# Rescheduling pass over the encoder-block kernel: projection weight prefetch, attention softmax order, Strassen operand preparation and the final norm tail

A Trainium2 kernel in Tile, reviewed for correctness before it was run.

## The reference

~~~python
import jax, jax.numpy as jnp
from jax import lax
import numpy as np
D_MODEL = 1024
BATCH = 1
SEQ = 1024
DEPTH = 1
GRID_W = 64
NA_HEAD_DIM = 64
NA_WIDTH = D_MODEL // 2
NA_HEADS = NA_WIDTH // NA_HEAD_DIM
NA_KH = 8
NA_KW = 16
GLA_HEADS = 4
GLA_VAL_WIDTH = D_MODEL - NA_WIDTH
GLA_DV = GLA_VAL_WIDTH // GLA_HEADS
GLA_DK = GLA_DV // 2
GLA_KEY_WIDTH = GLA_HEADS * GLA_DK
GLA_GATE_RANK = 16
GLA_GATE_NORM = 16.0
GLA_CHUNK = 64
D_MIX = NA_WIDTH + GLA_VAL_WIDTH
D_FF = 4 * D_MODEL
IN_SPLITS = [NA_WIDTH, NA_WIDTH, NA_WIDTH,
             GLA_KEY_WIDTH, GLA_KEY_WIDTH, GLA_VAL_WIDTH, GLA_VAL_WIDTH,
             GLA_GATE_RANK, GLA_GATE_RANK]
D_IN = sum(IN_SPLITS)
EPS = 1e-6
kernel_name = "hybrid_natten_gla_encoder_block"
def rmsnorm(x, g):
    xf = x.astype(jnp.float32)
    y = xf * lax.rsqrt(jnp.mean(xf * xf, axis=-1, keepdims=True) + EPS)
    return (y * g.astype(jnp.float32)).astype(x.dtype)
def neighbourhood_attention(q, k, v, rpb):
    B, T, H, dh = q.shape
    R = T // GRID_W
    W = GRID_W
    KH = min(NA_KH, R)
    KW = NA_KW
    grid = lambda t: t.reshape(B, R, W, H, dh).transpose(0, 3, 1, 2, 4)
    qg, kg, vg = grid(q), grid(k), grid(v)
    rows = jnp.arange(R)
    row_start = jnp.clip(rows - KH // 2, 0, R - KH)
    row_idx = row_start[:, None] + jnp.arange(KH)[None, :]
    k_rows = kg[:, :, row_idx]
    v_rows = vg[:, :, row_idx]
    scores = jnp.einsum('bhrqd,bhrikd->bhrqik', qg, k_rows).astype(jnp.float32)
    scores = scores * (dh ** -0.5)
    dr_idx = row_idx - rows[:, None] + (NA_KH - 1)
    cols = jnp.arange(W)
    dc = cols[None, :] - cols[:, None]
    dc_idx = jnp.clip(dc, -(KW - 1), KW - 1) + (KW - 1)
    bias = rpb.astype(jnp.float32)[:, dr_idx[:, None, :, None], dc_idx[None, :, None, :]]
    col_start = jnp.clip(cols - KW // 2, 0, W - KW)
    in_win = (cols[None, :] >= col_start[:, None]) & (cols[None, :] < col_start[:, None] + KW)
    scores = jnp.where(in_win[None, None, None, :, None, :], scores + bias[None], -jnp.inf)
    p = jax.nn.softmax(scores.reshape(B, H, R, W, KH * W), axis=-1).reshape(B, H, R, W, KH, W)
    out = jnp.einsum('bhrqik,bhrikd->bhrqd', p.astype(v.dtype), v_rows)
    return out.transpose(0, 2, 3, 1, 4).reshape(B, T, H * dh)
def gla_chunked(q, k, v, log_a, strict):
    B, H, T, dk = q.shape
    dv = v.shape[-1]
    C = GLA_CHUNK
    N = T // C
    q = q.reshape(B, H, N, C, dk)
    k = k.reshape(B, H, N, C, dk)
    v = v.reshape(B, H, N, C, dv)
    b = jnp.cumsum(log_a.reshape(B, H, N, C, dk), axis=-2)
    q_dec = q * jnp.exp(b)
    k_inv = k * jnp.exp(-b)
    mask = jnp.tril(jnp.ones((C, C), dtype=bool), k=-1 if strict else 0)
    A = jnp.where(mask, jnp.einsum('bhnid,bhnjd->bhnij', q_dec, k_inv), 0.0)
    o_intra = jnp.einsum('bhnij,bhnje->bhnie', A, v)
    b_last = b[..., -1:, :]
    contrib = jnp.einsum('bhncd,bhnce->bhnde', k * jnp.exp(b_last - b), v)
    decay = jnp.exp(b_last[..., 0, :])
    def step(S, inp):
        g, c = inp
        return g[..., None] * S + c, S
    S0 = jnp.zeros((B, H, dk, dv), dtype=contrib.dtype)
    _, S_prev = lax.scan(step, S0, (jnp.moveaxis(decay, 2, 0), jnp.moveaxis(contrib, 2, 0)))
    S_prev = jnp.moveaxis(S_prev, 0, 2)
    o = o_intra + jnp.einsum('bhncd,bhnde->bhnce', q_dec, S_prev)
    return o.reshape(B, H, T, dv)
def bidirectional_gla(q, k, v, r, z_f, z_b, gu_f, gb_f, gu_b, gb_b, norm_g):
    B, T, _ = q.shape
    bhtd = lambda t, d: t.reshape(B, T, GLA_HEADS, d).transpose(0, 2, 1, 3)
    qh = bhtd(q, GLA_DK) * (GLA_DK ** -0.5)
    kh = bhtd(k, GLA_DK)
    vh = bhtd(v, GLA_DV)
    log_a_f = jax.nn.log_sigmoid((z_f @ gu_f + gb_f).astype(jnp.float32)) / GLA_GATE_NORM
    log_a_b = jax.nn.log_sigmoid((z_b @ gu_b + gb_b).astype(jnp.float32)) / GLA_GATE_NORM
    la_f = bhtd(log_a_f, GLA_DK)
    la_b = bhtd(log_a_b, GLA_DK)
    fwd = gla_chunked(qh, kh, vh, la_f, strict=False)
    flip = lambda t: jnp.flip(t, axis=2)
    bwd = flip(gla_chunked(flip(qh), flip(kh), flip(vh), flip(la_b), strict=True))
    o = (fwd + bwd).astype(v.dtype).transpose(0, 2, 1, 3)
    o = rmsnorm(o, norm_g) * jax.nn.silu(r.reshape(B, T, GLA_HEADS, GLA_DV))
    return o.reshape(B, T, GLA_VAL_WIDTH)
def hybrid_mixer(h, ln_g, w_in, rpb, gu_f, gb_f, gu_b, gb_b, norm_g, w_out):
    B, T, _ = h.shape
    n = rmsnorm(h, ln_g)
    proj = n @ w_in
    offsets = [int(o) for o in np.cumsum(IN_SPLITS)[:-1]]
    qa, ka, va, qg, kg, vg, rg, zf, zb = jnp.split(proj, offsets, axis=-1)
    na_heads = lambda t: t.reshape(B, T, NA_HEADS, NA_HEAD_DIM)
    y_na = neighbourhood_attention(na_heads(qa), na_heads(ka), na_heads(va), rpb)
    y_gla = bidirectional_gla(qg, kg, vg, rg, zf, zb, gu_f, gb_f, gu_b, gb_b, norm_g)
    return jnp.concatenate([y_na, y_gla], axis=-1) @ w_out
def sqrelu_mlp(h, ln_g, w1, w2):
    u = rmsnorm(h, ln_g) @ w1
    return jnp.square(jax.nn.relu(u)) @ w2
def setup_inputs(seed: int = 0) -> dict:
    key = jax.random.key(seed)
    ks = jax.random.split(key, 16)
    nrm = lambda k, shape, s: jax.random.normal(k, shape, jnp.float32) * s
    L = DEPTH
    return {
        "x": nrm(ks[0], (BATCH, SEQ, D_MODEL), 1.0),
        "ln_mix_g": 1.0 + nrm(ks[1], (L, D_MODEL), 0.02),
        "w_in": nrm(ks[2], (L, D_MODEL, D_IN), D_MODEL ** -0.5),
        "na_rpb": nrm(ks[3], (L, NA_HEADS, 2 * NA_KH - 1, 2 * NA_KW - 1), 0.02),
        "gla_gate_up_fwd": nrm(ks[4], (L, GLA_GATE_RANK, GLA_KEY_WIDTH), GLA_GATE_RANK ** -0.5),
        "gla_gate_bias_fwd": nrm(ks[5], (L, GLA_KEY_WIDTH), 0.1),
        "gla_gate_up_bwd": nrm(ks[6], (L, GLA_GATE_RANK, GLA_KEY_WIDTH), GLA_GATE_RANK ** -0.5),
        "gla_gate_bias_bwd": nrm(ks[7], (L, GLA_KEY_WIDTH), 0.1),
        "gla_norm_g": 1.0 + nrm(ks[8], (L, GLA_DV), 0.02),
        "w_out": nrm(ks[9], (L, D_MIX, D_MODEL), D_MIX ** -0.5),
        "ln_ff_g": 1.0 + nrm(ks[10], (L, D_MODEL), 0.02),
        "w_ff1": nrm(ks[11], (L, D_MODEL, D_FF), D_MODEL ** -0.5),
        "w_ff2": nrm(ks[12], (L, D_FF, D_MODEL), D_FF ** -0.5),
        "ln_final_g": 1.0 + nrm(ks[13], (D_MODEL,), 0.02),
    }
def reference(x, ln_mix_g, w_in, na_rpb, gla_gate_up_fwd, gla_gate_bias_fwd,
              gla_gate_up_bwd, gla_gate_bias_bwd, gla_norm_g, w_out,
              ln_ff_g, w_ff1, w_ff2, ln_final_g):
    h = x
    for l in range(DEPTH):
        h = h + hybrid_mixer(h, ln_mix_g[l], w_in[l], na_rpb[l],
                             gla_gate_up_fwd[l], gla_gate_bias_fwd[l],
                             gla_gate_up_bwd[l], gla_gate_bias_bwd[l],
                             gla_norm_g[l], w_out[l])
        h = h + sqrelu_mlp(h, ln_ff_g[l], w_ff1[l], w_ff2[l])
    return rmsnorm(h, ln_final_g)
_drawn_inputs = setup_inputs
def setup_inputs(seed=0):
    import zlib
    import numpy as np
    out = dict(_drawn_inputs(seed))
    spreads = {}
    factors = {'ln_mix_g': 2.951,
     'na_rpb': 41.136,
     'gla_gate_bias_fwd': 4.035,
     'gla_gate_bias_bwd': 4.263,
     'gla_norm_g': 6.445,
     'ln_ff_g': 10.278,
     'ln_final_g': 7.498}
    for name, (base, spread) in spreads.items():
        noise = np.random.default_rng([zlib.crc32(name.encode()), seed]).standard_normal(out[name].shape)
        drawn = base * np.exp(spread * noise) if base else spread * noise
        out[name] = __import__('jax').numpy.asarray(drawn.astype(out[name].dtype))
    for name, factor in factors.items():
        out[name] = (out[name] * factor).astype(out[name].dtype)
    return out
~~~

## The kernel before

This version passed the check below.

Parts that the change does not touch are left out, as marked.

~~~python
from contextlib import ExitStack
import numpy as np
import concourse.bass as bass
import concourse.tile as tile
from concourse import mybir
from concourse._compat import with_exitstack
from concourse.masks import make_identity
F32 = mybir.dt.float32
F32R = mybir.dt.float32r
U32 = mybir.dt.uint32
AF = mybir.ActivationFunctionType
ALU = mybir.AluOpType
PSUM = bass.MemoryType.PSUM
DRAM = bass.MemoryType.DRAM
P = 128
D = 1024
T = 1024
H = 512
NK = D // P
ROWS, COLS = 16, 64
NB = 8
CW = 8
NH = 8
GH = 4
CH = 64
NCH = T // CH
FF = 4096
FCH = 4
EPS = 1e-6
LNSH = 2.0 ** -44
NEG = -1.0e36
GLA_PRE = 11
GLA_MID = 7
GLA_LATE = 8
GLA_FILL = (
# ... lines 36 to 39 left out
)
FILL_ORDER = (('v', 0), ('r', 0), ('v', 1), ('r', 1), ('q', 1), ('v', 2), ('v', 3), ('r', 3), ('r', 2), ('n', 0), ('k', 0))
BLOCKS = (4, 8, 5, 9, 1, 3, 6, 7, 11, 10, 12, 16, 20, 13, 17, 21, 14, 18, 22, 15, 19, 23)
HIGH_AT = 3
SOON = 200
SOON_B = 300
SOON_W = 100
SOON_O = 100
SOON_V = 50
NA_PRE = 8
NA_LATE = 4
NA_NEXT = 1
NA_FILL = (
# ... lines 53 to 57 left out
WARM = 8
@with_exitstack
def block_kernel(ctx, tc, xT, g_mix, w_in, w_z, rpb, na_mask, gu, gb, g_gla, sel_f, sel_b,
                 rst, w_out, g_ff, w1, w2, g_fin, out):
    nc = tc.nc
    V, S, DMA, G = nc.vector, nc.scalar, nc.sync, nc.gpsimd
    L = "left"
    R = "right"
    pool = lambda name, side, bufs=1: tc.tile_pool(name=name, bufs=bufs, side=side)
    ps = ctx.enter_context(tc.tile_pool(name="ps", bufs=2, space=PSUM))
    dr = ctx.enter_context(tc.tile_pool(name="dr", bufs=1, space=DRAM))
    cst = ctx.enter_context(pool("cst", L))
    ctx.enter_context(pool("padl", L)).tile([P, 16], F32, tag="padl", name="padl")
    stg_stack = ExitStack()
    stg = stg_stack.enter_context(pool("stg", L, 2))
    ctx.enter_context(pool("padr", R)).tile([P, 24], F32, tag="padr", name="padr")
    def bank(tag, name):
        return ps.tile([P, H], F32, tag=tag, name=name)
    ident = cst.tile([P, P], F32, tag="ident", name="ident")
    make_identity(nc, ident)
    ones = cst.tile([P, P], F32, tag="ones", name="ones")
    V.memset(ones, 1.0)
    gmix = cst.tile([P, NK], F32, tag="gmix", name="gmix")
    gff = cst.tile([P, NK], F32, tag="gff", name="gff")
    gfin = cst.tile([P, NK], F32, tag="gfin", name="gfin")
    ggla = cst.tile([P, 1], F32, tag="ggla", name="ggla")
    gbs = cst.tile([P, GH], F32, tag="gbs", name="gbs")
# ... lines 85 to 87 left out
    small = cst.tile([P, 8], F32, tag="small", name="small")
# ... lines 89 to 101 left out
    PE = Ordered()
    class Fill:
        def __init__(self):
            self.gens, self.lates = [], []
        def add(self, gen, name=None):
            self.gens.append((gen, name))
        def later(self, steps, do, name):
            self.lates.append([steps, do, name])
        def step(self):
            try:
                next(self.gens[0][0])
# ... lines 113 to 127 left out
        def until(self, name):
            while any(n == name for _, n in self.gens):
                self.step()
            while any(t[2] == name for t in self.lates):
                self.lates.pop(0)[1]()
    def weights(block, eng=None):
        with tc.high_priority(offset=SOON_W):
            wf = stg.tile([P, D], F32, tag="wf", name="wf")
            load = DMA.dma_start(wf, block)
            if eng is not None:
                return split(wf, eng)
            tc.keep_in_program_order(load)
            wl = stg.tile([P, D], F32R, tag="wl", name="wl")
            tc.keep_in_program_order(S.activation(wl, wf, AF.Copy, scale=-1.0))
            tc.keep_in_program_order(G.dma_start(wl, block, accum_op=ALU.add))
            return wf, wl
    parts = {}
    def block_parts(blk):
        if not parts:
            parts[blk] = weights(w_in[blk], G)
        n = BLOCKS.index(blk) + 1
        if n < len(BLOCKS):
            parts[BLOCKS[n]] = weights(w_in[BLOCKS[n]])
        return parts.pop(blk)
    def high_part(blk):
        n = BLOCKS.index(blk) + 1
        if n < len(BLOCKS):
            wf, wl = parts[BLOCKS[n]]
            wh = stg.tile([P, D], F32R, tag="wh", name="wh")
            with tc.high_priority(offset=SOON_W):
                tc.keep_in_program_order(S.copy(wh, wf))
            parts[BLOCKS[n]] = wh, wl
    def split(wf, eng=None, steps=1):
        wh = stg.tile([P, D], F32R, tag="wh", name="wh")
        wl = stg.tile([P, D], F32R, tag="wl", name="wl")
        for i in range(steps):
            c = slice(i * D // steps, (i + 1) * D // steps)
            S.copy(wh[:, c], wf[:, c])
            (eng or V).tensor_tensor(wl[:, c], wf[:, c], wh[:, c].bitcast(F32), op=ALU.subtract)
        return wh, wl
    def product(dst, w, xh, xl, ks=range(NK), woff=0, first=True, last=True):
        wh, wl = w
        for k in ks:
# ... lines 171 to 180 left out
    def rstd_from(v, scale, wk, tag, n, tmp=None, bufs=1, y=None, split=False):
        if y is None:
            y = wk.tile([P, n], F32, tag=tag + "y", name=tag + "y")
        t = wk.tile([P, n], F32, tag=tmp or tag + "t", name=tag + "t", bufs=bufs)
        S.activation(t, v, AF.Ln, bias=epsb, scale=scale * LNSH)
        S.activation(y, t, AF.Exp, bias=expb, scale=-0.5)
        u = wk.tile([P, n], F32, tag=tmp or tag + "u", name=tag + "u", bufs=bufs)
# ... lines 188 to 195 left out
    yg_pool = ctx.enter_context(ExitStack())
    yg_p = yg_pool.enter_context(pool("yg", L))
    yg = [yg_p.tile([P, T], F32, tag=f"yg{h}", name=f"yg{h}") for h in range(GH)]
    n_stack = ExitStack()
    n_p = n_stack.enter_context(pool("nT", R))
    nh = n_p.tile([P, NK, T], F32R, tag="nh", name="nh")
    nl = n_p.tile([P, NK, T], F32R, tag="nl", name="nl")
    rms = n_p.tile([P, T], F32, tag="rms", name="rms")
    def proj_part(d, w, c0, n):
        c = slice(c0, c0 + n)
        return product(d[:, c0 % H:c0 % H + n], w, lambda k: nh[:, k, c], lambda k: nl[:, k, c])
    def proj(blk, evac):
        w = block_parts(blk)
        for hf in range(2):
            d = bank("mm", f"proj{blk}_{hf}")
            for k, _ in enumerate(proj_part(d, w, hf * H, H)):
                if not hf and k == HIGH_AT:
                    high_part(blk)
                yield
            evac(hf, d)
    fill = Fill()
    k_stack = ExitStack()
    gk = k_stack.enter_context(pool("glak", R))
    gla_stack = ExitStack()
    g0 = gla_stack.enter_context(pool("gla0", R))
    zT = g0.tile([P, T], F32R, tag="zT", name="zT")
    guh = g0.tile([P, GH * P], F32R, tag="guh", name="guh")
    gul = g0.tile([P, GH * P], F32R, tag="gul", name="gul")
    rsts = g0.tile([P, H], F32, tag="rsts", name="rsts")
    qd, kd = {}, {}
    def qk_evac(g, which):
        dic, sc, t = ((qd, 0.125, "q"), (kd, 1.0, "k"))[which]
        for i in range(2):
            dic[2 * g + i] = (g0 if t == "q" and i else gk).tile([P, T], F32, tag={"k0": "k00", "q0": "k10", "k1": "k20"}.get(f"{t}{i}", "qd1"), name=f"{t}d{2*g+i}")
        def ev(hf, d):
            c = slice(hf * H, (hf + 1) * H)
            for i in range(2):
                dst = dic[2 * g + i]
                a, b = (slice(0, 64), slice(64, 128))[::1 - 2 * i]
                with tc.high_priority(offset=SOON * g):
                    V.scalar_tensor_tensor(dst[a, c], d[a, :], sc, rms[a, c], op0=ALU.mult, op1=ALU.mult)
                S.copy(dst[b, c], dst[a, c])
        return ev
    Q = 256
    with pool("x", R) as xp:
        xq, wf0 = [], []
        wzf = xp.tile([P, NK, 32], F32, tag="wzf", name="wzf")
        wz = xp.tile([P, NK, P], F32R, tag="wz", name="wz")
        V.memset(wz.bitcast(U32), 0)
        guf = xp.tile([P, GH * P], F32, tag="guf", name="guf")
        def load_x(q):
            xs = xp.tile([P, NK, Q], F32, tag="xs", name="xs", bufs=4)
# ... lines 248 to 250 left out
        def load_w(blk):
            wf = stg.tile([P, D], F32, tag="wf", name="wf")
# ... lines 253 to 285 left out
        def z_evac(hf):
            c = slice(hf * H, (hf + 1) * H)
            zf = xp.tile([64, H], F32, tag="zf", name="zf")
# ... lines 289 to 343 left out
    def nat(d):
        return d.rearrange("p (r b c) -> p b r c", r=8, b=NB)
    def na_proj(p, nm, parts, tmp):
        def ev(hf, d):
            t = tmp()
# ... lines 349 to 362 left out
    rpb1 = dr.tile([CW, NH, 3, 31, CW], F32, tag="rpb1", name="rpb1")
    rpb2 = dr.tile([P, NH, 3, P], F32, tag="rpb2", name="rpb2")
# ... lines 365 to 373 left out
    with pool("gla", R) as gp:
# ... lines 375 to 377 left out
        def gla_v(h):
            vt = gp.tile([P, NCH // 2, P], F32, tag="vtok", name=f"vtok{h}", bufs=2)
            vtok[h] = vt
            def ev(hf, d):
                tmp = gp.tile([P, H], F32, tag="g1", name="vtmp", bufs=2)
# ... lines 383 to 391 left out
        def gla_r(h):
            def ev(hf, d):
                c = slice(hf * H, (hf + 1) * H)
                tm = yn_p.tile([P, 2, H], F32, tag=f"yn{2 + hf}", name="rtm")
# ... lines 396 to 410 left out
        def make_masks():
            selF = gp.tile([P, 1, P], F32, tag="selF", name="selF")
            selB = gp.tile([P, 1, P], F32, tag="selB", name="selB")
            G.dma_start(selF, sel_f)
            G.dma_start(selB, sel_b)
            asb = [gp.tile([P, 4, P], F32, tag=f"asb{i}", name=f"asb{i}") for i in range(2)]
# ... lines 417 to 419 left out
        def gla_gates(h, between=0):
            b = g0.tile([P, T], F32, tag="b", name=f"b{h}")
            for hf in range(2):
# ... lines 423 to 427 left out
                t = gp.tile([P, H], F32, tag="g0", name="lt", bufs=2)
                m = gp.tile([P, H], F32, tag="g1", name="lm", bufs=2)
# ... lines 430 to 439 left out
        def gla_keys(h, b):
            b3 = b.rearrange("p (n c) -> p n c", c=CH)
            kD = g0.tile([P, T], F32, tag="kD", name=f"kD{h}")
            dec = gp.tile([P, NCH], F32, tag="dec", name=f"dec{h}", bufs=2)
            bl = gp.tile([P, NCH], F32, tag="bl", name=f"bl{h}")
# ... lines 445 to 451 left out
            qD = gp.tile([P, T], F32, tag="qD", name=f"qD{h}", bufs=2)
            kI = gp.tile([P, T], F32, tag="kI", name=f"kI{h}", bufs=2)
# ... lines 454 to 458 left out
        def gla_ktok(h, kD):
            kt = g0.tile([P, NCH // 2, P], F32, tag="kt", name=f"kt{h}", bufs=2)
# ... lines 461 to 466 left out
            st = gp.tile([P, NCH, P], F32, tag="st", name=f"st{h}")
# ... lines 468 to 512 left out
        def gla_inter(hf, ob, st, qD):
# ... lines 514 to 517 left out
            sq = gp.tile([P, H], F32, tag="g0", name="osq", bufs=2)
            with tc.high_priority(offset=SOON):
                S.activation(sq, ob, AF.Square)
            return sq
        def gla_norm(h, hf, ob, sq):
            c = slice(hf * H, (hf + 1) * H)
            v = bank("t", f"ov{h}_{hf}")
# ... lines 525 to 533 left out
        def first_q(_):
            q0.extend(yn_p.tile([P, T], F32R, tag=f"yn{2 + i}", name=f"q0{i}") for i in range(2))
            yield from na_proj(0, "q", q0, lambda: gp.tile([P, H], F32, tag="g1", name="qt", bufs=2))
        def first_k(_):
            k0.extend(gk.tile([P, T], F32R, tag=f"k{i}0", name=f"k{i}0p0") for i in range(3))
            yield from na_proj(0, "k", k0, lambda: gp.tile([P, H], F32, tag="g1", name="qt", bufs=2))
# ... lines 540 to 590 left out
    yn = [yn_q.tile([P, T], F32, tag=f"yn{h}", name=f"yn{h}") for h in range(2)]
    KO = (4, 5, 6, 7, 0, 1, 2, 3)
    yhl, vhl = {}, {}
    yk = lambda k: yn[k] if k < 4 else yg[k - 4]
    half = lambda pl, name: pl.tile([P, NK, 2, H], F32R, tag="half", name=name)
# ... lines 596 to 602 left out
    def out_mm(o, hf, w, ks):
        t = yhl[hf]
        return product(o, w, lambda k: t[:, KO.index(k), 0, :], lambda k: t[:, KO.index(k), 1, :], ks=ks)
    def sums(hf, d, ks, eng=None, w=None, ahead=()):
        w = w or weights(w_out[d], eng)
        o = bank("mm", f"op{hf}_{d}")
# ... lines 609 to 616 left out
    soon = lambda name: tc.tile_pool(name=name, bufs=1, side=L, reuse_waits="tile")
    with soon("na") as ap, soon("qkv") as qp:
        ap.tile([P, 2, 3], F32, tag="sm", name="sm", bufs=4)
        msk, bt0, pt0 = None, None, {}
        for tag in ("pt00", "pt01", "x", "msk", "pt10", "pad", "bt", "pt11", "vhl"):
            if tag == "msk":
                msk = ap.tile([P, 4, P], F32, tag="msk", name="msk")
            elif tag == "x":
                ap.tile([P, 384], F32, tag="x", name="xsc", bufs=4)
            elif tag == "pad":
                ap.tile([P, 256], F32, tag="pad", name="pad")
            elif tag == "bt":
                bt0 = ap.tile([P, 2, 7, P], F32, tag="bt", name="bt0")
            elif tag == "vhl":
                vhl[0] = ap.tile([P, NB, 2, P], F32R, tag="vhl", name="vhl0")
            else:
                pt0[tag] = ap.tile([P, 3, 3, P], F32R, tag=tag, name=f"pt0{tag[2:]}")
        with tc.high_priority(offset=SOON_B):
            G.dma_start(msk, na_mask)
        def bias_for(p):
            bt = bt0 if p == 0 else ap.tile([P, 2, 7, P], F32, tag="bt", name=f"bt{p}")
            DMA.dma_start(bt[:, :, 0:3, :], rpb2[:, 2 * p:2 * p + 2, :, :])
            masked(bt, (3,))
            return bt
        def masked(bt, places):
            rows = msk[:, 3:4, :].to_broadcast([P, 2, P])
            for o, src, m in ((3, 1, rows), (5, 0, rows), (0, 0, msk[:, 0:3, :])):
# ... lines 644 to 648 left out
        def qk_tiles(p):
            f = lambda pl, tag: pl.tile([P, T], F32R, tag=tag, name=f"{tag}p{p}")
            q = q0 if p == 0 else [f(yn_p, "yn3"), f(qp, "qc")] if p == 2 else [f(qp, "qa"), f(qp, "qb")]
            return q, k0 if p == 0 else [f(qp if p % 2 else gk, f"k{i}{p % 2}") for i in range(3)]
        def na_v(p):
            vT = []
            def transposes():
                if p:
                    vhl[p] = ap.tile([P, NB, 2, P], F32R, tag="vhl", name=f"vhl{p}")
# ... lines 658 to 668 left out
            def ev(hf, d):
                if not hf:
                    vT.append((gk if p % 2 else qp).tile([P, T], F32, tag=f"k2{1 - p % 2}", name=f"vT{p}"))
                with tc.high_priority(offset=SOON):
                    V.tensor_tensor(perm(vT[0], hf), nat(d), nat(rms[:, hf * H:(hf + 1) * H]), op=ALU.mult)
                if hf:
                    fill.later(NA_LATE, transposes, ("v", p))
            return proj(20 + p, ev)
        def softmax(p, b, q, k, bt):
            k0, k1 = max(b - 1, 0), min(b + 1, NB - 1)
            n = (k1 - k0 + 1) * P
            boff = 384 if b == 0 else 640 if b == NB - 1 else 0
            sc = [bank("s", f"sc{p}_{b}_{i}") for i in range(2)]
            c, kc = slice(b * P, (b + 1) * P), slice(k0 * P, (k1 + 1) * P)
            for i in range(2):
                PE.matmul(sc[i][:, :n], q[i][:, c], k[i][:, kc], start=True, stop=False)
            for i in range(2):
                o = slice(i * 64, (i + 1) * 64)
                PE.matmul(sc[i][:, :n], q[i][o, c], k[2][o, kc], start=False, stop=True)
            sm = ap.tile([P, 2, 3], F32, tag="sm", name="sm", bufs=4)
            xs = []
            for i in range(2):
                x = ap.tile([P, 384], F32, tag="x", name="xsc", bufs=4)
                V.tensor_tensor_reduce(x[:, :n], sc[i][:, :n], bt.rearrange("p h a b -> p h (a b)")[:, i, boff:boff + n], -0.125, 3.0e38,
                                       op0=ALU.add, op1=ALU.min, accum_out=sm[:, i, 0:1])
                S.activation(x[:, :n], x[:, :n], AF.Exp, scale=-1.0, bias=sm[:, i, 0:1],
                             accum_out=sm[:, i, 1:2])
                V.reciprocal(sm[:, i, 2:3], sm[:, i, 1:2])
                V.tensor_scalar(x[:, :n], x[:, :n], sm[:, i, 2:3], None, op0=ALU.mult)
                xs.append(x)
            return xs
        def turn(p, b, xs, pt):
            k0, k1 = max(b - 1, 0), min(b + 1, NB - 1)
            nk = k1 - k0 + 1
            for i in range(2):
                tb = bank("t", f"pt{p}_{b}_{i}")
                for j in range(nk):
                    PE.transpose(tb[:, j * P:(j + 1) * P], xs[i][:, j * P:(j + 1) * P], ident)
                runs = []
                for j in range(nk):
                    kt = k0 + j
                    off = (kt % 3) * 3 + b - kt + 1
                    if runs and runs[-1][1] + 2 == off:
                        runs[-1][1] = off
                        runs[-1][3] += 1
# ... lines 714 to 716 left out
                for o0, o1, j, m in runs:
# ... lines 718 to 720 left out
                    V.tensor_tensor(flat[1][:, o0:o1 + 1:2, :], src, hi.bitcast(F32), op=ALU.subtract)
        def pv(p, kt, pt, ob):
            lo, hi = min(kt + 1, 3), max(kt - 1, 4)
            todo = [(0, kt, max(kt - 1, 0), lo)] if kt <= 4 else []
# ... lines 725 to 739 left out
            if kt in (4, NB - 1):
                for i in range(2):
                    evac_o(p, i, bk, ob[i, bk])
        def evac_o(p, i, bk, o):
            tmp = qp.tile([P, H], F32, tag="qt", name="otmp", bufs=2)[0:64, :]
# ... lines 745 to 748 left out
        qt = lambda: qp.tile([P, H], F32, tag="qt", name="qt", bufs=2)
        qk = qk_tiles(0)
        fill.add(na_v(0), ("v", 0))
        ly = qp.tile([P, T], F32, tag="qc", name="ly")[:, 0:H]
        lt, lu = qt(), qt()
        S.activation(lt, v_last, AF.Ln, bias=epsb, scale=LNSH / P)
        S.activation(ly, lt, AF.Exp, bias=expb, scale=-0.5)
        S.activation(lu, v_last, AF.Identity, bias=epsn, scale=-0.5 / P)
        S.activation(lt, ly, AF.Square)
        with tc.high_priority(offset=SOON_B):
            bt = bias_for(0)
        fill.run(NA_PRE)
        xs = softmax(0, 0, *qk, bt)
        tc.keep_in_program_order(V.tensor_tensor(lt, lt, lu, op=ALU.mult))
        V.scalar_tensor_tensor(ly, lt, 1.5, ly, op0=ALU.add, op1=ALU.mult)
        c = slice(H, T)
        V.tensor_tensor(ly, yg[GH - 1][:, c], ly, op=ALU.mult)
        V.tensor_tensor(yg[GH - 1][:, c], ly, o_last, op=ALU.mult)
        masked(bt, (5, 0))
        for p in range(NH // 2):
            if p > 1:
                yn.append(yn_p.tile([P, T], F32, tag=f"yn{p}", name=f"yn{p}"))
            if p + 1 < NH // 2:
                nxt = qk_tiles(p + 1)
                fill.add(na_proj(p + 1, "q", nxt[0], qt))
                fill.add(na_proj(p + 1, "k", nxt[1], qt), ("k", p + 1))
                fill.add(na_v(p + 1), ("v", p + 1))
            pt = [[pt0.pop(f"pt{i}{j}") if p == 0 else
                   ap.tile([P, 3, 3, P], F32R, tag=f"pt{i}{j}", name=f"pt{p}{i}{j}") for j in range(2)]
                  for i in range(2)]
            ob = {}
            for b in range(NB):
                fill.at(NA_FILL, p, b, 0)
                if b + 1 < NB:
                    xn = softmax(p, b + 1, *qk, bt)
                fill.at(NA_FILL, p, b, 1)
                turn(p, b, xs, pt)
                if b + 1 == NB and p + 1 < NH // 2:
                    fill.until(("k", p + 1))
                    qk, bt = nxt, bias_for(p + 1)
                    fill.run(NA_NEXT)
                    xn = softmax(p + 1, 0, *qk, bt)
                    masked(bt, (5, 0))
                xs = xn
                fill.at(NA_FILL, p, b, 2)
                if b == 2:
                    fill.until(("v", p))
                    pv(p, 0, pt, ob)
                if b > 1:
                    pv(p, b - 1, pt, ob)
                if b == 2 and p + 1 == NH // 2:
                    k_stack.close()
                    n_stack.close()
                    hT = ctx.enter_context(pool("h", R)).tile([P, NK, T], F32, tag="hT", name="hT")
                    a1 = ctx.enter_context(pool("a1", R))
                    yhl[0] = half(a1, "y0")
                    DMA.dma_start(hT[:, :, 0:H], xT[:, :, 0:H])
                    to_parts(0, KO[:2], V)
                    for d in range(NK):
                        fill.add(sums(0, d, KO[:-1], G, ahead=KO[2:-1] if d == 0 else ()))
            pv(p, NB - 1, pt, ob)
    a2 = ctx.enter_context(pool("a2", R))
    a3 = yg_pool.enter_context(pool("a3", L))
# ... lines 812 to 815 left out
    def ff_in(hf, d):
        c = slice(hf * H, (hf + 1) * H)
        if d == 0:
            acc[hf] = sq = yp.tile([P, H], F32, tag="acc", name=f"acc{hf}")
        else:
            sq = yp.tile([P, H], F32, tag="sq", name="sq2")
# ... lines 822 to 830 left out
    def normed_h(dst, hf, d, r):
        V.scalar_tensor_tensor(dst, hT[:, d, hf * H:(hf + 1) * H], gff[:, d:d + 1], r,
                               op0=ALU.mult, op1=ALU.mult)
    def to_two(h, l, x, eng=None, kept=False):
        c = S.copy(h, x)
        if kept:
# ... lines 837 to 842 left out
    wf = stg.tile([P, D], F32, tag="wf", name="wf")
# ... lines 844 to 849 left out
    def out_w(d):
        wf = stg.tile([P, D], F32, tag="wf", name="wf")
        DMA.dma_start(wf, w_out[d])
        places = w3 if d % 3 == 1 else stg
        wh = places.tile([P, D], F32R, tag="wh", name="wh")
        wl = places.tile([P, D], F32R, tag="wl", name="wl")
# ... lines 856 to 869 left out
    for d in range(1, NK):
# ... lines 871 to 877 left out
        if 2 < d < NK - 1:
            for k in (2 * d - 6, 2 * d - 5):
                nf = yp.tile([P, H], F32, tag="nf", name="nf")
# ... lines 881 to 884 left out
    late = lambda name: tc.tile_pool(name=name, bufs=1, side=L, reuse_waits="tile")
# ... lines 886 to 888 left out
    KW = {1: "A11", 2: "A12", 3: "S4", 4: "A22", 5: "S1", 6: "S2", 7: "S3"}
    KB = {1: "B11", 2: "B21", 3: "B22", 4: "T4", 5: "T1", 6: "T2", 7: "T3"}
    FIRST_SUMS = {"S3": ("A11", "A11", "A21", ALU.subtract), "S2": (None, "A22", "S3", ALU.subtract),
                  "S1": ("A21", "A21", "A22", ALU.add), "S4": ("A12", "A12", "S2", ALU.subtract)}
    SECOND_SUMS = {"S1": (None, "A21", "A22", ALU.add), "S3": ("A21", "A11", "A21", ALU.subtract),
# ... lines 894 to 898 left out
    class Weights:
        def __init__(self, src, order, table=None):
            self.t, self.table = {}, table
            for q in order:
                self.t[q] = mw.tile([P, D], F32, tag="raw", name=q, bufs=4)
                kp(DMA.dma_start(self.t[q], src[("A11", "A12", "A21", "A22").index(q)]))
        def sum_by_dma(self, dst, a, b, src):
            self.t[dst] = t = mu.tile([P, D], F32, tag="S", name=dst)
            kp(G.dma_start(t, src[("A11", "A12", "A21", "A22").index(a)]))
            kp(G.dma_start(t, src[("A11", "A12", "A21", "A22").index(b)], accum_op=ALU.add))
        def sum(self, dst, i):
            t, (place, a, b, op) = self.t, self.table[dst]
            if dst not in t:
                t[dst] = t[place] if place else mu.tile([P, D], F32, tag="S", name=dst)
            c = slice(i * H, (i + 1) * H)
            kp(V.tensor_tensor(t[dst][:, c], t[a][:, c], t[b][:, c], op=op))
        def high(self, key, i):
            ph = mp.tile([P, H], F32R, tag="ph", name="ph", bufs=3)
# ... lines 917 to 919 left out
        def low(self, hx):
            pl = mp.tile([P, H], F32R, tag="pl", name="pl", bufs=3)
            low(pl, hx[1], hx[0], V)
            return hx[0], pl
    def ub(name):
        return mu.tile([P, H], F32, tag="ub", name=name, bufs=9)
    def uhigh(x):
        uh = mp.tile([P, H], F32R, tag="uh", name="uh", bufs=3)
        kp(S.copy(uh, x))
        return uh, x
    def ulow(hx, eng):
        ul = mp.tile([P, H], F32R, tag="ul", name="ul", bufs=3)
# ... lines 932 to 936 left out
    class Stage:
        gated = False
        def early(self, p, i): pass
        def late(self, p, i): pass
        def prep1(self, p, i): pass
        def sums(self, p, i): pass
        def acts(self, p, i): pass
# ... lines 944 to 994 left out
    class Second(Stage):
# ... lines 996 to 1001 left out
        def tsum(self, key, i):
            a, b = {"T2": ("B22", "T1"), "T3": ("T2", "B11"), "T4": ("B21", "T2")}[key]
            u, pl = self.u, self.place
            kp(V.tensor_tensor(u[pl[key], i], u[pl.get(a, a), i], u[pl.get(b, b), i], op=ALU.subtract))
        def early(self, p, i):
            for key, n in {(1, 0): (("S2", 0),), (1, 1): (("S4", 0),), (5, 0): (("T2", 0),),
                           (5, 1): (("T2", 1),), (6, 0): (("S4", 1),), (6, 1): (("T3", 0),),
                           (3, 0): (("T3", 1),), (2, 0): (("T4", 0),), (2, 1): (("T4", 1),)}.get((p, i), ()):
                (self.w.sum if key[0] == "S" else self.tsum)(key, n)
        def late(self, p, i):
            if (p, i) == (1, 0):
                self.w.sum("S2", 1)
        def prep2(self, p, i):
# ... lines 1015 to 1018 left out
            else:
                self.pw[p, i] = self.w.low(self.w.high(KW[p], i))
                self.hu[p, i] = uhigh(x)
        def prep1(self, p, i):
            if i:
                self.pw[p, i] = self.w.low(self.hw[p, i])
        def lows(self, p, i, gate=None, eng=G):
            self.pu[p, i], op = ulow(self.hu[p, i], eng)
            if gate is not None:
                tc.add_manual_dep(op.ins, gate.ins.name,
                                  mybir.DependencyInfo(mybir.DependencyClass.Sync, mybir.DependencyReason.DATA),
                                  reason="beside sums from PSUM")
        def mm(self, p, i, lows=(), s=slice(0, H), done=True):
            (wh, wl), (uh, ul) = self.pw[p, i], self.pu[p, i]
            for j in range(4):
                k = (p in (1, 6, 7, 4), j)
                new = p in (1, 2, 5) and i == 0
                if new:
                    self.b[k] = bank(("o", "t")[j // 2] if p == 1 else ("mm", "s")[j // 2], f"f{p}_{j}")
                o = self.b[k]
                for n, (a, x) in enumerate(((wh, uh), (wl, uh), (wh, ul))):
                    m = PE.matmul(o[:, s], a[:, j * P:(j + 1) * P], x[:, s], start=new and n == 0,
                                  stop=i == 1 and n == 2, skip_group_check=True)
                if i:
                    self.add(p, j, o, s)
# ... lines 1044 to 1052 left out
    class FirstPlain(Stage):
# ... lines 1054 to 1064 left out
        def prep2(self, p, kh):
            ph, x = self.w.high(f"A{p[1] // 2 + 1}{kh + 1}", p[1] % 2)
            pl = mp.tile([P, H], F32R, tag="pl", name="pl", bufs=3)
# ... lines 1068 to 1083 left out
        def acts(self, p, kh):
            hf, m = p
            if kh:
                u = self.u[f"B{m // 2 + 1}{hf + 1}", m % 2] = ub(f"u{m}{hf}")
                relu2(u, self.last)
    halves, jobs, at = [], {}, [0]
    def stage(st):
        halves.extend((st, p, i) for p, i in st.order)
    def job(k, do, *args):
        jobs.setdefault(k, []).append((do, args))
    def prepare(k):
        get = lambda n: halves[n] if 0 <= n < len(halves) else None
        st, p, i = halves[k]
        if get(k - 1):
            halves[k - 1][0].sums(*halves[k - 1][1:])
        st.early(p, i)
        for n, what in ((k + 1, "prep1"), (k + 2, "prep2")):
            if get(n):
                getattr(halves[n][0], what)(*halves[n][1:])
        if isinstance(st, FirstPlain) and get(k + 1)[0] is not st:
            for n in (k + 1, k + 2):
                halves[n][0].lows(*halves[n][1:], eng=V)
        st.late(p, i)
        if get(k - 1):
            halves[k - 1][0].acts(*halves[k - 1][1:])
        for do, args in jobs.get(k, ()):
            do(*args)
    def go_on(n):
        for _ in range(n):
            k = at[0]
            st, p, i = halves[k]
            prepare(k)
            lows = []
            if k + 1 < len(halves) and halves[k + 1][0].gated and halves[k + 1][2] == 0:
                lows = [(halves[n][0], halves[n][1:]) for n in (k + 1, k + 2)]
            if st.gated:
                st.mm(p, i, lows)
            else:
                if not isinstance(st, FirstPlain):
                    for t, q in lows:
                        t.lows(*q)
# ... lines 1125 to 1128 left out
    with tc.high_priority(offset=150):
        for n in range(2):
            p, i = f1.order[n]
            ph = mp.tile([P, H], F32R, tag="ph", name="ph", bufs=3)
            pl = mp.tile([P, H], F32R, tag="pl", name="pl", bufs=3)
# ... lines 1134 to 1145 left out
    for key in ("T1", "B22", "T4"):
        npt[key] = (n3.tile([P, 4, 2, H], F32R, tag=key, name=key), 0)
# ... lines 1148 to 1151 left out
    def whole(dst, key, k):
        h, l = place(key, k)
        kp(G.tensor_tensor(dst, h.bitcast(F32), l.bitcast(F32), op=ALU.add))
    def put(key, k, x):
        h, l = place(key, k)
        kp(S.copy(h, x))
        owed.append((l, x, h))
    def settle():
        while owed:
            low(*owed.pop(0), V)
    b = {}
    def normed(key, k):
        c = {"B12": 0, "B22": 1}[key]
        if k == 0 and "S" not in b:
            b["S"] = mu.tile([P, D], F32, tag="S", name="b0")
        b[key, k] = t = (b["S"][:, c * H:(c + 1) * H] if k == 0 else
                         mp.tile([P, H], F32, tag=("uh", "ul")[c], name=f"b{c}{k}", bufs=3))
        kp(V.scalar_tensor_tensor(t, hT[:, 4 * c + k, H:T], gff[:, 4 * c + k:4 * c + k + 1], r1,
                                  op0=ALU.mult, op1=ALU.mult))
        settle()
        put(key, k, t)
    def sums123(k, step):
        b12, b22 = b["B12", k], b["B22", k]
        h, l = place("B11", k)
        if step == 0:
            x = ub("t3")
            kp(V.tensor_tensor(x, b22, b12, op=ALU.subtract))
            settle()
            put("T3", k, x)
            kp(V.tensor_tensor(b12, b12, h.bitcast(F32), op=ALU.subtract))
        else:
            kp(V.tensor_tensor(b12, b12, l.bitcast(F32), op=ALU.subtract))
            settle()
            put("T1", k, b12)
            kp(V.tensor_tensor(b22, b22, b12, op=ALU.subtract))
            settle()
            put("T2", k, b22)
    def sum4(k, step):
        if step == 0:
            settle()
            b["x", k] = x = [mp.tile([P, H], F32, tag=tag, name=f"b4{k}", bufs=3) for tag in ("uh", "ul")]
            whole(x[0], "B21", k)
            whole(x[1], "T2", k)
        else:
            x = b["x", k]
            kp(V.tensor_tensor(x[0], x[0], x[1], op=ALU.subtract))
            put("T4", k, x[0])
    f1.late_lows = True
    for n, k in enumerate((2, 2, 3, 3, 4, 5, 5, 6)):
        job(k, normed, ("B12", "B22")[n // 4], n % 4)
    for k in range(4):
        for step in range(2):
            job(7 + 2 * k + step, sums123, k, step)
    job(15, settle)
    job(9, lambda: f2.w.sum_by_dma("S1", "A21", "A22", w2[0]))
    for k in range(4):
        for step in range(2):
            job(31 + 2 * k + step, sum4, k, step)
    job(39, settle)
    f1.after = f2 = Second(0, f1.u)
    stage(f2)
    f1 = First(1)
# ... lines 1214 to 1224 left out
    def part(t, n, x):
        kp(S.copy(t[:, n, 0, :], x))
        low(t[:, n, 1, :], x, t[:, n, 0, :], V)
    def wpart(n):
        part(w7, n, wt.t[f"A{n // 4 + 1}{n % 4 // 2 + 1}"][:, n % 2 * H:(n % 2 + 1) * H])
    def upart(n):
        part(u7, n, f1.u[f"B{n % 4 // 2 + 1}{n // 4 + 1}", n % 2])
    k0 = len(halves)
    for n, do, q in ((8, wpart, 0), (9, wpart, 1), (10, wpart, 2), (11, wpart, 3), (12, upart, 4), (12, upart, 5),
                     (13, upart, 6)):
        job(k0 - 14 + n, do, q)
    go_on(14)
    beside = [(f1.acts, (4, 1)), (upart, (7,))]
    beside += [(wpart, (n,)) for n in range(4, 8)] + [(upart, (n,)) for n in range(4)]
    def aside(n):
        for _ in range(min(n, len(beside))):
            do, args = beside.pop(0)
            do(*args)
    def finish(c0, n, acc, sq, last):
        c = slice(c0, c0 + n)
        v = bank("mm", f"vf_{c0}")
        PE.matmul(v[:, :n], ones, acc, start=True, stop=False)
        PE.matmul(v[:, :n], ones, sq, start=False, stop=True)
        r = rstd_from(v[:, :n], 1.0 / D, mp, "f", n, "uh", 3, split=True, y=ub("fy")[:, :n])
        yield
        for k0 in range(0, NK, 2):
            for k in (k0, k0 + 1):
                (V if last else G).tensor_tensor(hT[:, k, c], hT[:, k, c], r, op=ALU.mult)
            kp(DMA.dma_start(out[:, k0:k0 + 2, c], hT[:, k0:k0 + 2, c]))
            yield
    aside(2)
    before = iter(())
    for c0, n in ((H, H), (0, Q), (Q, Q)):
        c = slice(c0, c0 + n)
        cu = slice(c0 % H, c0 % H + n)
        acc = sq = None
        for d in range(NK):
            o = bank("o" if d % 2 else "t", f"f7_{d}_{c0}")[:, :n]
            for k in range(4):
                w = [w7[:, d // 4 * 4 + k, x, d % 4 * P:(d % 4 + 1) * P] for x in range(2)]
                u = [u7[:, c0 // H * 4 + k, x, cu] for x in range(2)]
                for m, (a, x) in enumerate(((w[0], u[0]), (w[1], u[0]), (w[0], u[1]))):
                    PE.matmul(o, a, x, start=k == m == 0, stop=k == 3 and m == 2)
            kp(V.tensor_tensor(hT[:, d, c], hT[:, d, c], o, op=ALU.add))
            if d > 1:
                kp(V.tensor_tensor(acc, acc, sq, op=ALU.add))
            sq = (bank("s", "fsq") if 0 < d < NK - 1 else ub("fsq"))[:, :n]
            kp(S.activation(sq, hT[:, d, c], AF.Square))
            if d == 0:
                acc = sq
            aside(1)
            kp(S.activation(hT[:, d, c], hT[:, d, c], AF.Copy, scale=gfin[:, d:d + 1]))
            if d > 0:
                next(before, None)
        before = finish(c0, n, acc, sq, c0 == Q)
    for _ in before:
        pass
def _layout(x, ln_mix_g, w_in, na_rpb, gla_gate_up_fwd, gla_gate_bias_fwd, gla_gate_up_bwd,
            gla_gate_bias_bwd, gla_norm_g, w_out, ln_ff_g, w_ff1, w_ff2, ln_final_g):
    f = np.float32
    col = lambda g: np.ascontiguousarray(np.asarray(g).reshape(NK, P).T)
    def blocks(w):
        n = w.shape[1] // P
        return np.ascontiguousarray(
            w.reshape(NK, P, n, P).transpose(2, 1, 0, 3).reshape(n, P, D))
    w = np.asarray(w_in)[0]
    order = np.concatenate([np.arange(1536, 3072), np.arange(0, 1536)])
    nchunk = FF // P // FCH
    w1q = np.asarray(w_ff1)[0].reshape(2, 4, P, nchunk, 2, 2, P).transpose(3, 4, 0, 2, 5, 1, 6)
    w2q = np.asarray(w_ff2)[0].reshape(nchunk, 2, 2, P, 2, 4, P).transpose(0, 4, 1, 3, 2, 5, 6)
    gu = np.zeros((P, GH, P), f)
    for o in (0, 32, 64, 96):
        gu[o:o + 16, :, 0:64] = np.asarray(gla_gate_up_fwd)[0].reshape(16, GH, 64)
        gu[o + 16:o + 32, :, 64:128] = np.asarray(gla_gate_up_bwd)[0].reshape(16, GH, 64)
    gb = np.concatenate([np.asarray(gla_gate_bias_fwd)[0].reshape(GH, 64).T,
                         np.asarray(gla_gate_bias_bwd)[0].reshape(GH, 64).T], axis=0)
# ... lines 1301 to 1333 left out
_ORDER = ["xT", "g_mix", "w_in", "w_z", "rpb", "na_mask", "gu", "gb", "g_gla", "sel_f", "sel_b",
          "rst", "w_out", "g_ff", "w1", "w2", "g_fin"]
def kernel(**inputs):
# ... lines 1337 to 1341 left out
    for name in _ORDER:
        a = host[name]
        arrays[f"in_{name}"] = a
        args.append(nc.dram_tensor(f"in_{name}", a.shape, mybir.dt.from_np(a.dtype),
                                   kind="ExternalInput").ap())
    args.append(nc.dram_tensor("out_0", (P, NK, T), F32, kind="ExternalOutput").ap())
# ... lines 1348 to 1353 left out
~~~

## The change

The change removes stalls at several seams without altering the mathematics. Weights for the block after next are requested as soon as a block's last matmul is emitted, and the late part of the last GLA head's norm moves behind the second softmax. In the last head pair one softmax is issued early. In the MLP, T4 is built in three steps instead of two and one weight low part is prepared a half earlier. The last output chunk feeds its last two squares straight into the ones-matmul and stores its last two rows separately.

~~~diff
--- before.py
+++ after.py
@@ -39,12 +39,13 @@
     (13, 4, 3, 4, 5, 4, 3, 3, 3, 0, 7),
 )
 FILL_ORDER = (('v', 0), ('r', 0), ('v', 1), ('r', 1), ('q', 1), ('v', 2), ('v', 3), ('r', 3), ('r', 2), ('n', 0), ('k', 0))
 BLOCKS = (4, 8, 5, 9, 1, 3, 6, 7, 11, 10, 12, 16, 20, 13, 17, 21, 14, 18, 22, 15, 19, 23)
-HIGH_AT = 3
+HIGH_AT = 0, 6
 SOON = 200
 SOON_B = 300
 SOON_W = 100
+SOON_M = 100
 SOON_O = 100
 SOON_V = 50
 NA_PRE = 8
 NA_LATE = 4
@@ -141,14 +142,16 @@
             tc.keep_in_program_order(S.activation(wl, wf, AF.Copy, scale=-1.0))
             tc.keep_in_program_order(G.dma_start(wl, block, accum_op=ALU.add))
             return wf, wl
     parts = {}
+    def begin_parts(blk, ahead):
+        n = BLOCKS.index(blk) + ahead
+        if n < len(BLOCKS):
+            parts[BLOCKS[n]] = weights(w_in[BLOCKS[n]])
     def block_parts(blk):
         if not parts:
             parts[blk] = weights(w_in[blk], G)
-        n = BLOCKS.index(blk) + 1
-        if n < len(BLOCKS):
-            parts[BLOCKS[n]] = weights(w_in[BLOCKS[n]])
+            begin_parts(blk, 1)
         return parts.pop(blk)
     def high_part(blk):
         n = BLOCKS.index(blk) + 1
         if n < len(BLOCKS):
@@ -208,11 +211,13 @@
         w = block_parts(blk)
         for hf in range(2):
             d = bank("mm", f"proj{blk}_{hf}")
             for k, _ in enumerate(proj_part(d, w, hf * H, H)):
-                if not hf and k == HIGH_AT:
+                if (hf, k) == HIGH_AT:
                     high_part(blk)
                 yield
+            if hf:
+                begin_parts(blk, 2)
             evac(hf, d)
     fill = Fill()
     k_stack = ExitStack()
     gk = k_stack.enter_context(pool("glak", R))
@@ -688,10 +693,11 @@
             sm = ap.tile([P, 2, 3], F32, tag="sm", name="sm", bufs=4)
             xs = []
             for i in range(2):
                 x = ap.tile([P, 384], F32, tag="x", name="xsc", bufs=4)
-                V.tensor_tensor_reduce(x[:, :n], sc[i][:, :n], bt.rearrange("p h a b -> p h (a b)")[:, i, boff:boff + n], -0.125, 3.0e38,
-                                       op0=ALU.add, op1=ALU.min, accum_out=sm[:, i, 0:1])
+                with tc.high_priority(offset=SOON_M if p == 0 and b < 2 else 0):
+                    V.tensor_tensor_reduce(x[:, :n], sc[i][:, :n], bt.rearrange("p h a b -> p h (a b)")[:, i, boff:boff + n], -0.125, 3.0e38,
+                                           op0=ALU.add, op1=ALU.min, accum_out=sm[:, i, 0:1])
                 S.activation(x[:, :n], x[:, :n], AF.Exp, scale=-1.0, bias=sm[:, i, 0:1],
                              accum_out=sm[:, i, 1:2])
                 V.reciprocal(sm[:, i, 2:3], sm[:, i, 1:2])
                 V.tensor_scalar(x[:, :n], x[:, :n], sm[:, i, 2:3], None, op0=ALU.mult)
@@ -758,13 +764,8 @@
         with tc.high_priority(offset=SOON_B):
             bt = bias_for(0)
         fill.run(NA_PRE)
         xs = softmax(0, 0, *qk, bt)
-        tc.keep_in_program_order(V.tensor_tensor(lt, lt, lu, op=ALU.mult))
-        V.scalar_tensor_tensor(ly, lt, 1.5, ly, op0=ALU.add, op1=ALU.mult)
-        c = slice(H, T)
-        V.tensor_tensor(ly, yg[GH - 1][:, c], ly, op=ALU.mult)
-        V.tensor_tensor(yg[GH - 1][:, c], ly, o_last, op=ALU.mult)
         masked(bt, (5, 0))
         for p in range(NH // 2):
             if p > 1:
                 yn.append(yn_p.tile([P, T], F32, tag=f"yn{p}", name=f"yn{p}"))
@@ -775,13 +776,19 @@
                 fill.add(na_v(p + 1), ("v", p + 1))
             pt = [[pt0.pop(f"pt{i}{j}") if p == 0 else
                    ap.tile([P, 3, 3, P], F32R, tag=f"pt{i}{j}", name=f"pt{p}{i}{j}") for j in range(2)]
                   for i in range(2)]
-            ob = {}
+            ob, early = {}, []
             for b in range(NB):
                 fill.at(NA_FILL, p, b, 0)
                 if b + 1 < NB:
-                    xn = softmax(p, b + 1, *qk, bt)
+                    xn = early.pop() if early else softmax(p, b + 1, *qk, bt)
+                if p == b == 0:
+                    tc.keep_in_program_order(V.tensor_tensor(lt, lt, lu, op=ALU.mult))
+                    V.scalar_tensor_tensor(ly, lt, 1.5, ly, op0=ALU.add, op1=ALU.mult)
+                    c = slice(H, T)
+                    V.tensor_tensor(ly, yg[GH - 1][:, c], ly, op=ALU.mult)
+                    V.tensor_tensor(yg[GH - 1][:, c], ly, o_last, op=ALU.mult)
                 fill.at(NA_FILL, p, b, 1)
                 turn(p, b, xs, pt)
                 if b + 1 == NB and p + 1 < NH // 2:
                     fill.until(("k", p + 1))
@@ -791,8 +798,10 @@
                     masked(bt, (5, 0))
                 xs = xn
                 fill.at(NA_FILL, p, b, 2)
                 if b == 2:
+                    if p + 1 == NH // 2:
+                        early.append(softmax(p, b + 2, *qk, bt))
                     fill.until(("v", p))
                     pv(p, 0, pt, ob)
                 if b > 1:
                     pv(p, b - 1, pt, ob)
@@ -1019,9 +1028,9 @@
             else:
                 self.pw[p, i] = self.w.low(self.w.high(KW[p], i))
                 self.hu[p, i] = uhigh(x)
         def prep1(self, p, i):
-            if i:
+            if i and (p, i) not in self.pw:
                 self.pw[p, i] = self.w.low(self.hw[p, i])
         def lows(self, p, i, gate=None, eng=G):
             self.pu[p, i], op = ulow(self.hu[p, i], eng)
             if gate is not None:
@@ -1102,8 +1111,9 @@
                 getattr(halves[n][0], what)(*halves[n][1:])
         if isinstance(st, FirstPlain) and get(k + 1)[0] is not st:
             for n in (k + 1, k + 2):
                 halves[n][0].lows(*halves[n][1:], eng=V)
+            halves[k + 2][0].prep1(*halves[k + 2][1:])
         st.late(p, i)
         if get(k - 1):
             halves[k - 1][0].acts(*halves[k - 1][1:])
         for do, args in jobs.get(k, ()):
@@ -1187,16 +1197,17 @@
             settle()
             put("T2", k, b22)
     def sum4(k, step):
         if step == 0:
-            settle()
             b["x", k] = x = [mp.tile([P, H], F32, tag=tag, name=f"b4{k}", bufs=3) for tag in ("uh", "ul")]
             whole(x[0], "B21", k)
             whole(x[1], "T2", k)
-        else:
+        elif step == 1:
             x = b["x", k]
             kp(V.tensor_tensor(x[0], x[0], x[1], op=ALU.subtract))
-            put("T4", k, x[0])
+            settle()
+        else:
+            put("T4", k, b["x", k][0])
     f1.late_lows = True
     for n, k in enumerate((2, 2, 3, 3, 4, 5, 5, 6)):
         job(k, normed, ("B12", "B22")[n // 4], n % 4)
     for k in range(4):
@@ -1204,11 +1215,11 @@
             job(7 + 2 * k + step, sums123, k, step)
     job(15, settle)
     job(9, lambda: f2.w.sum_by_dma("S1", "A21", "A22", w2[0]))
     for k in range(4):
-        for step in range(2):
+        for step in range(3):
             job(31 + 2 * k + step, sum4, k, step)
-    job(39, settle)
+    job(40, settle)
     f1.after = f2 = Second(0, f1.u)
     stage(f2)
     f1 = First(1)
     stage(f1)
@@ -1239,45 +1250,51 @@
     def aside(n):
         for _ in range(min(n, len(beside))):
             do, args = beside.pop(0)
             do(*args)
-    def finish(c0, n, acc, sq, last):
+    def finish(c0, n, terms, last):
         c = slice(c0, c0 + n)
         v = bank("mm", f"vf_{c0}")
-        PE.matmul(v[:, :n], ones, acc, start=True, stop=False)
-        PE.matmul(v[:, :n], ones, sq, start=False, stop=True)
+        for i, x in enumerate(terms):
+            PE.matmul(v[:, :n], ones, x, start=i == 0, stop=i == len(terms) - 1)
         r = rstd_from(v[:, :n], 1.0 / D, mp, "f", n, "uh", 3, split=True, y=ub("fy")[:, :n])
         yield
         for k0 in range(0, NK, 2):
             for k in (k0, k0 + 1):
                 (V if last else G).tensor_tensor(hT[:, k, c], hT[:, k, c], r, op=ALU.mult)
-            kp(DMA.dma_start(out[:, k0:k0 + 2, c], hT[:, k0:k0 + 2, c]))
+                if last and k0 == NK - 2:
+                    kp(DMA.dma_start(out[:, k:k + 1, c], hT[:, k:k + 1, c]))
+            if not last or k0 < NK - 2:
+                kp(DMA.dma_start(out[:, k0:k0 + 2, c], hT[:, k0:k0 + 2, c]))
             yield
     aside(2)
     before = iter(())
     for c0, n in ((H, H), (0, Q), (Q, Q)):
         c = slice(c0, c0 + n)
         cu = slice(c0 % H, c0 % H + n)
-        acc = sq = None
         for d in range(NK):
             o = bank("o" if d % 2 else "t", f"f7_{d}_{c0}")[:, :n]
             for k in range(4):
                 w = [w7[:, d // 4 * 4 + k, x, d % 4 * P:(d % 4 + 1) * P] for x in range(2)]
                 u = [u7[:, c0 // H * 4 + k, x, cu] for x in range(2)]
                 for m, (a, x) in enumerate(((w[0], u[0]), (w[1], u[0]), (w[0], u[1]))):
                     PE.matmul(o, a, x, start=k == m == 0, stop=k == 3 and m == 2)
             kp(V.tensor_tensor(hT[:, d, c], hT[:, d, c], o, op=ALU.add))
-            if d > 1:
+            own = NK - (2 if c0 == Q else 1)
+            if 1 < d <= own:
                 kp(V.tensor_tensor(acc, acc, sq, op=ALU.add))
-            sq = (bank("s", "fsq") if 0 < d < NK - 1 else ub("fsq"))[:, :n]
+            sq = (bank("s", "fsq") if 0 < d < own else ub("fsq"))[:, :n]
             kp(S.activation(sq, hT[:, d, c], AF.Square))
             if d == 0:
-                acc = sq
-            aside(1)
+                acc, terms = sq, []
+                terms.append(acc)
+            elif d >= own:
+                terms.append(sq)
+            aside(2 if d == 5 else 1)
             kp(S.activation(hT[:, d, c], hT[:, d, c], AF.Copy, scale=gfin[:, d:d + 1]))
             if d > 0:
                 next(before, None)
-        before = finish(c0, n, acc, sq, c0 == Q)
+        before = finish(c0, n, terms, c0 == Q)
     for _ in before:
         pass
 def _layout(x, ln_mix_g, w_in, na_rpb, gla_gate_up_fwd, gla_gate_bias_fwd, gla_gate_up_bwd,
             gla_gate_bias_bwd, gla_norm_g, w_out, ln_ff_g, w_ff1, w_ff2, ln_final_g):
~~~

## The check

The check is the build for the chip, then a run in the instruction-level simulator with its race detector on. The run must end, and the outputs must be finite and agree with the reference within bounds. The ways it can end:

A. it passes
B. a data race: two accesses to the same memory (SBUF, PSUM or DRAM) that nothing orders, a PSUM bank conflict among them
C. a semaphore race: a wait that different increments can meet, or an increment or clear that is not ordered with a wait and can change what the wait sees
D. deadlock or hang: instructions wait on each other for ever, whether the build finds the cycle, the simulator stops, or the run times out
E. NaN or inf turns up in an output or on the way
F. wrong values: finite, but they differ from the reference by more than the check allows
G. a read of memory that was never written or still holds another tile's data, or an access out of bounds
H. the build refuses the kernel: no space, an operand or instruction that the hardware rules do not allow, or a check of the builder such as low-precision accumulation
I. the chip stops the program with an error

## The review, before the run

**Projection weights (`stg`, two slots each of `wf`, `wl`, `wh`).** The first call finds `parts` empty and runs `begin_parts(blk, 1)`. Every block then ends with `begin_parts(blk, 2)`. When block n starts, `parts` holds n and n+1, so `parts.pop(blk)` and `high_part` find their keys, and the last two blocks request nothing.
- `wl` of n+2 takes the slot of `wl` of n. `begin_parts` stands after the `proj_part` loop of `hf == 1`, so every reader of that slot is already emitted.
- - `wf` of n was last read by the copy to `wh` of n, during block n-1, from the second block on.
- `wh` of n+1 is taken at `(hf, k) == (0, 6)`, when block n-1 has no matmul left. The old value 3 and the fill counts fit eight yields per half, so 6 is reached.

**Postponed `ly` chain.** `lt` and `lu` hold both `qt` slots, and `fill.at(NA_FILL, 0, 0, 0)` now runs before they are released. The next `qt` user is the `hf` 0 evacuation of block 13. `NA_PRE` has run 8 of the 16 steps of block 20, so that evacuation lies about 17 steps away. The whole pass has roughly 56 steps for 24 fill calls, so a single call should not reach it. `na_v(0)` itself writes a `k21` tile, not `qt`. `ly` sits in `qc`, next used for p = 2. `turn(0, 0)` still follows the chain. `NA_FILL` and the tag of `o_last` are not shown, so this place deserves the least trust.

**Early softmax.** At p = 3, b = 2 it computes b = 4. Trip b = 3 pops it in place of `softmax(p, 4)`, and `early` is renewed for each p. `x` has four slots: softmax 3 and softmax 4 use them all, and `turn(3, 2)` has already emitted the last reads of softmax 2. `sm` has four slots and needs two. The two `s` banks wait only for the reductions of softmax 3. q and k for p = 3 live in `qp`, not in the pools closed later in that trip. `offset=0` for `high_priority` already occurs as `SOON * g`.

**`prep1` moved forward.** At the last FirstPlain half (k = 15) the `pl` tiles of 15, 16 and 17 are live, which is three of three slots. Half 14's matmuls are already emitted. `prep2` of 17 has filled `hw` just before. The guard `(p, i) not in self.pw` stops a second allocation at k = 16.

**`sum4`.** Counting 16 + 14 halves, jobs 31 to 40 fall in First(1), halves 30 to 43. The `uh` tile of one k lives from 31+2k to 34+2k, so at most two of three slots are in use. Job 33 runs `put` for k = 0 before the allocation for k = 1, and job 34 settles it. The last settle is at 40. p = 4 is the last product, as `(f1.acts, (4, 1))` indicates, so T4 is first read at 42. Second(1) asks for `uh` at `prepare(42)`.

**Final norm.** For the first two chunks `own` = 7: `acc` takes squares 0 to 6 and `terms` is `[acc, sq7]`. For `c0 == Q`, `own` = 6: `acc` takes 0 to 5 and `terms` is `[acc, sq6, sq7]`. Each square counts once.
- Squares used as matmul operands come from `ub`, which is SBUF; the PSUM page of the Trainium skill says PE cannot read PSUM.
- `terms` is rebound to a new list at d = 0, so the pending `finish` generator keeps its own.
- The three matmuls form one group with a single start and a single stop.
- `ub` has nine slots. Four u tiles are already consumed, and the chunks fit.
- `wpart(4..7)` run in the asides of d = 0..3, ahead of d = 4. `upart(0..3)` finish by d = 6, ahead of the second chunk.
- The last chunk stores rows 0–5 in pairs and rows 6 and 7 singly, so none is missed or repeated.

**Numerics.** Only the place of a few fp32 additions moves.

A 0.89, B 0.01, C 0.01, D 0.04, E 0.01, F 0.02, G 0.01, H 0.01, I 0.00

Forecast: A

## The result

The version passed the check. It also gave the right result on a Trainium2 chip.

## Which parts matter

Each of these was run through the same check:

- the change without its part at lines 148 to 693 (from `n = BLOCKS.index(blk) + 1`) of the kernel before: was refused by the build ("AssertionError: matmul: lhsT has dtype dt.float32 and rhs dt.float32r; when either input is float32 or float32r both must have the same dtype (the compiler back end fails NEFF generation with NCC_IBIR034 "Mixing of 32-bit and non-32-bit Matmult inputs not supported"); tensor_copy one operand into a tile of the other's dtype /   line 113, in step: next(self.gens[0][0]) /   line 216, in proj: for k, _ in enumerate(proj_part(d, w, hf * H, H)):")

## Why

**High parts of the projection weights.** This is the only place where a run with a part left out decides.

- `weights` without an engine returns `(wf, wl)`, and `wf` is plain `F32`. `high_part` replaces it with the `F32R` tile `wh`.
- `HIGH_AT` became the pair `0, 6`, and the test became `if (hf, k) == HIGH_AT:`.
- The run without the block_parts-to-softmax part kept the pair but went back to `if not hf and k == HIGH_AT:`. An integer never equals a pair, so by the code `proj` never calls `high_part` and `wf` goes to the matmul. The build refused it: "lhsT has dtype dt.float32 and rhs dt.float32r".
- The full change builds, so `(0, 6)` is reached within the first half. A `k` beyond the last yield should have ended in the same refusal (not run).

**Weight slots, two per tag in `stg`.** `begin_parts(blk, 2)` stands after the `proj_part` loop of the second half, so every matmul on block n's `wl` is emitted before block n+2's `wl` takes that slot. From the second block on, `wf` of block n was last read by `S.copy(wh, wf)` during block n-1. Asking for n+2 at the head of block n would have put a third `wl` before the reads of the first (not run). `parts` holds n and n+1 when n starts, so `parts.pop(blk)` finds its key.

**Postponed `ly` chain.** `lt` and `lu` hold both `qt` slots until the chain, which now follows `fill.at(NA_FILL, p, b, 0)` and the second softmax. It is enough for the `qt` slots that the fill call does not reach a projection that asks for `qt`. The counts are left out. The pass shows that the full version neither deadlocks nor races here, but not by what margin.

**Early softmax.** It is issued after `turn(p, b, xs, pt)` of the same trip, so softmax 2 has had its last reads when softmax 4 takes two of the four `x` slots. Its operands for p = 3 lie in `qp`, outside the pools that `k_stack.close()` and `n_stack.close()` end. Without the pop in `early.pop() if early else softmax(p, b + 1, *qk, bt)`, softmax 4 would have been computed twice (not run).

**`prep1` a half earlier.** `prep2` of half k+2 runs earlier in the same `prepare` and fills `hw` (in lines left out); then `halves[k + 2][0].prep1` takes the third `pl` slot. The guard `(p, i) not in self.pw` keeps the next `prepare` from allocating another `pl` for the same half.

**`sum4` in three steps.** Part k of T4 is subtracted at job 32+2k, copied at 33+2k and settled at 34+2k. The last is settled by `job(40, settle)`, moved from 39 because k = 3 is now put at 39. Left at 39, that settle would have followed the put in the same job list, since jobs run in the order added. That would bring the low part forward again rather than break the values (not run).

**Last norm.** `own` is 7 for two chunks and 6 for the last.

- `if 1 < d <= own` stops the running sum before a square that has its own place in `terms`. Without the upper bound, the last chunk would have counted square 6 twice.
- `0 < d < own` puts those squares in `ub`, which is SBUF. Had `NK - 1` stayed there, square 6 of the last chunk would have been a matmul operand in PSUM, which the PSUM page of the Trainium skill rules out.
- `terms` is a new list in each chunk, so the waiting `finish` keeps its own.
- The last pair of rows is stored singly under `last and k0 == NK - 2`, and the pair store is skipped by the opposite condition.

Not settled: the margins in slots and fill steps, and whether each move saves time.

## On a chip

The version also gave the right result on a Trainium2 chip, so correctness was not left to the simulator alone. The squares in the `s` banks are written by ScalarE and read by VectorE; the PSUM page of the Trainium skill says a collision there raises an error and spoils data. The check counts a PSUM bank conflict among its data races, and it reported none. Nothing shown says how much time the new order saves.

## The review in hindsight

The forecast was right. Among the steps it rested on were the slot argument "`begin_parts` stands after the `proj_part` loop of `hf == 1`, so every reader of that slot is already emitted", and for the norm "Each square counts once", worked out for both values of `own`.

The review also checked that `(hf, k) == (0, 6)` is reached, and the run with a part left out shows why `high_part` matters: when `proj` never calls it, the build refuses the kernel over mixed dtypes. The review counted the yields but did not say what a miss would cost. `weights` returning `wf` as `F32` beside an `F32R` `wl`, together with the matmul's dtype rule, would have shown that the build itself would expose it.

The place named as least trustworthy, the `ly` chain, rested on counts that are left out. That was a fair choice and it held.

## What to carry to other kernels

When a prefetch is moved further ahead, count the slots of each tag separately and, where the new request is kept in program order ahead of work that the old tile's reads need, place it after the last emitted read of the tile whose slot it takes. When a constant changes its type, look at every comparison with it: here an integer compared with a pair would silently skip a conversion, and the matmul's dtype rule turned that into a build refusal. When a running sum is cut short so that its last terms go elsewhere, check that each term is counted once and that terms fed to a matmul lie in SBUF.
